# A change to a kernel

A Trainium2 kernel in raw Bass. Each change is traced through the code before it is run; then its result is given, and at the end why.

## The inputs

From the reference program:

~~~python
D_MODEL = 1024
BATCH = 1
SEQ = 512
DEPTH = 1
GRID_W = 64
CTX_LEN = 256
N_MIXERS = 2
N_A_LAYERS = (DEPTH + N_MIXERS - 1) // N_MIXERS
N_B_LAYERS = DEPTH // N_MIXERS
POOL_WINDOWS = (2, 4, 8, 16)
POOL_GROUPS = 4
POOL_GROUP_DIM = D_MODEL // POOL_GROUPS
NA_HEADS = 16
NA_HEAD_DIM = D_MODEL // NA_HEADS
WIN_H = 8
WIN_W = 16
COL_BAND = 2 * WIN_W
D_FF = 2816
CONV_W = 3
ADA_CHUNKS = 6
EPS = 1e-6
NEG_INF = -1e30
DEPTH_2 = 2
CHUNK = 64
Q_BLOCK = 128
N_HEADS = 16
HEAD_DIM = 64
D_ATT = N_HEADS * HEAD_DIM
SSM_GROUP = 16
D_SSM = D_MODEL
N_GROUPS = D_SSM // SSM_GROUP
STATE = 64
_FF_RAW = -(-8 * D_MODEL // 3)
D_FF_2 = -(-_FF_RAW // 256) * 256
N_FOX = (DEPTH_2 + 1) // 2
N_S5 = DEPTH_2 // 2
DT_MIN = 1e-3
DT_MAX = 1e-1
_drawn_inputs = setup_inputs
def setup_inputs(seed=0):
    out = dict(first_inputs(seed))
    for name, value in second_inputs(seed + 1).items():
        if name != "x":
            out[name + "_2"] = value
    return out
def setup_inputs(seed=0):
    import zlib
    import numpy as np
    out = dict(_drawn_inputs(seed))
    spreads = {}
    factors = {'ffn_conv_b': 3.846,
     'fox_q_gain_2': 4.061,
     'fox_k_gain_2': 4.102,
     's5_lam_re_2': 200.0,
     'mix_post_gain_2': 2.757,
     'ffn_post_gain_2': 3.717,
     's5_log_dt_2': 37.28,
     's5_lam_im_2': 34.456,
     's5_b_re_2': 48.048,
     's5_b_im_2': 48.224,
     's5_c_re_2': 48.864,
     's5_c_im_2': 48.12}
    for name, (base, spread) in spreads.items():
        noise = np.random.default_rng([zlib.crc32(name.encode()), seed]).standard_normal(out[name].shape)
        drawn = base * np.exp(spread * noise) if base else spread * noise
        out[name] = jnp.asarray(drawn.astype(out[name].dtype))
    for name, factor in factors.items():
        out[name] = (out[name] * factor).astype(out[name].dtype)
    return out
~~~

## The kernel

This version passes the check below. Parts that the changes do not touch are left out, as marked.

~~~python
from contextlib import ExitStack
import numpy as np
import concourse.bass as bass
from concourse import mybir
P = 128
F32 = mybir.dt.float32
F32R = mybir.dt.float32r
BF16 = mybir.dt.bfloat16
ALU = mybir.AluOpType
ACT = mybir.ActivationFunctionType
D = 1024
T = 512
TB = T // P
KT = D // P
# ... lines 15 to 24 left out
HEADS = 16
HD = D // HEADS
QB = T // P
NEG = -1e30
BLK = 8
NBLK = T // BLK
CH = 16
# ... lines 32 to 35 left out
HALF = T
# ... lines 37 to 46 left out
LEAD = 3
# ... lines 48 to 57 left out
S_QKG = S_V + KT
S_FO = S_QKG + 3 * KT
# ... lines 60 to 72 left out
        for first in (S_DN1, S_DN2, S_DN3):
# ... lines 74 to 82 left out
LAST = 5
# ... lines 84 to 86 left out
        self.eng, self.sem, self.n = eng, sem, 0
    def add(self, ins):
        ins.then_inc(self.sem, 1)
        self.n += 1
    def settle(self):
        self.eng.wait_ge(self.sem, self.n)
def build(nc, dram, out):
    with ExitStack() as ctx:
# ... lines 95 to 102 left out
        def sb(name, shape, dt=F32):
            return at(name, shape, dt, region(int(np.prod(shape)) * (2 if dt == BF16 else 4) // 4))
        def sem(name):
            return ctx.enter_context(nc.semaphore(name))
        xt = sb("xt", [TB, D])
        h_at = region(2 * KT * T)
        hh = at("hh", [KT, T], F32R, h_at)
        hl = at("hl", [KT, T], F32R, h_at + 4 * KT * T)
# ... lines 111 to 131 left out
        eps = sb("eps", [1])
        scrap = sb("scrap", [1])
        ident = sb("ident", [P])
        blk64 = sb("blk64", [P])
        ones_f = sb("ones_f", [P])
        ident_bf = sb("ident_bf", [P], BF16)
# ... lines 138 to 146 stand in the diff
        bias_a = sb("bias_a", [TB])
        std1 = sb("std1", [TB])
        std2 = sb("std2", [TB])
        rn1 = sb("rn1", [TB])
# ... lines 151 to 166 left out
        def in_hid(name, shape, dt, col):
            assert col + int(np.prod(shape)) <= HT * 2 * T, name
            return at(name, shape, dt, hid_at + 4 * col)
# ... lines 170 to 191 left out
        scale_bc = at("scale_bc", [D], F32, scr_at)
        band_f = in_h("band_f", [3, 4, BAND], F32, 0)
        rcnt = in_h("rcnt", [4, T + 2 * PAD], F32, KT * T)
        junk_x = in_h("junk_x", [D], F32, KT * T - D)
# ... lines 196 to 207 stand in the diff
        wf_hi = in_hid("wf_hi", [KT, P], F32R, FX + 2 * T)
# ... lines 209 to 221 stand in the diff
        KW = KPAD + P
        b_raw = in_h("b_raw", [2, PAIRS, CH], F32, 0)
        r_tab = in_h("r_tab", [2, 4, P], F32, 0)
        cc = in_h("cc", [2, PAIRS, CH], F32, D)
# ... lines 226 to 252 left out
        y_dram = nc.dram_tensor("y_scratch", (KT, P, T), F32, kind="Internal").ap()
        q_dram = nc.dram_tensor("q_scratch", (KT, P, 8, P), F32, kind="Internal").ap()
        bank = [ctx.enter_context(nc.psum_tensor(f"bank{i}", [P, T], F32)) for i in range(8)]
# ... lines 256 to 267 left out
        lo_done = sem("lo_done")
        slot_mm = sem("slot_mm")
# ... lines 270 to 314 left out
        dve_own = sem("dve_own")
# ... lines 316 to 339 left out
        z_ready = sem("z_ready")
        sel_done = sem("sel_done")
        sqh_done = sem("sqh_done")
        qf_done = sem("qf_done")
        hs_mm = sem("hs_mm")
        ln_done = sem("ln_done")
        hr_done = sem("hr_done")
# ... lines 347 to 352 stand in the diff
        pt_mm = sem("pt_mm")
        pth_done = sem("pth_done")
        pt_done = sem("pt_done")
        pv_mm = sem("pv_mm")
        o_done = sem("o_done")
# ... lines 358 to 383 left out
            return bank[BANK_B[q] + b]
        def vcols(name):
            return slice(VCOL[name], VCOL[name] + KT)
        def rows(g):
# ... lines 388 to 400 stand in the diff
        def h_view(h, q, b, half):
            tiles = h[:, 4 * half:4 * half + 4, :]
            if q == 3:
                return tiles.rearrange("p k (s j) -> p k s j", s=BLK)[:, :, :, CH * b:CH * b + CH]
            return tiles[:, :, P * b:P * b + P]
        def t_view(src, q):
            if q == 3:
                return src.rearrange("p (k j s) -> p k s j", k=4, s=BLK)
            return src.rearrange("p (k t) -> p k t", k=4)
# ... lines 410 to 418 left out
        def y_read(eng, i):
# ... lines 420 to 422 left out
            src = y_dram[i].rearrange("(s c) (g j) -> g c s j", c=CH, g=8)
# ... lines 424 to 427 left out
        def _(sp):
            def ring_free(n):
                if n >= RING:
                    sp.wait_ge(slot_mm, n - RING + 1)
            def load_fm(n, src):
                ring_free(n)
                sp.dma_start(raw[:, n % RING, :], src).then_inc(raw_full[n % RING], 16)
# ... lines 435 to 637 left out
        def _(act):
            own = Tally(act, act_own)
            def hi(n):
                if n >= SLOTS:
                    return
                act.wait_ge(raw_full[n % RING], RAW_LANDED[n])
                if n < S_UP1:
                    act.wait_ge(pool_ws, n + 1)
                act.activation(w_hi[:, n % RING, :], raw[:, n % RING, :], ACT.Copy).then_inc(hi_done, 1)
# ... lines 647 to 653 left out
            def squares_a(q, n_last):
                act.wait_ge(slot_mm, n_last + 1)
                for b in range(TB):
                    if b >= 2:
                        act.wait_ge(sqa_done, TB * q + b - 1)
                    act.activation(junk[:, b % 2, :], bank_a(q, b)[:, :], ACT.Square,
                                   scale=1 / 32, accum_out=ss_a[:, b:b + 1]).then_inc(sqa_done, 1)
            def evict_h(q, b):
                for h in range(2):
                    act.wait_ge(t_mm, 8 * q + 2 * b + h + 1)
                    src = bank_a(q, 2 * (b % 2) + h)[:, :]
                    act.activation(h_view(hh, q, b, h), t_view(src, q), ACT.Copy).then_inc(hh_done, 1)
            def boundary(q, first):
                for b in range(TB):
# ... lines 668 to 672 left out
                    act.activation(junk[:, b % 2, :], bank_b(q, b)[:, :], ACT.Square,
                                   scale=1 / 32, accum_out=ss_b[:, b:b + 1]).then_inc(sqb_done, 1)
# ... lines 675 to 691 left out
                    own.add(act.activation(junk_h[:, :], xt[:, b, :], ACT.Square, scale=1 / 32,
                                           accum_out=ss_x[:, b:b + 1]))
# ... lines 694 to 701 left out
            def out_half(q, b):
                act.wait_ge(t_mm, 8 * q + 2 * b + 1)
                src = bank_a(q, 2 * (b % 2))[:, :]
                act.activation(of[:, 0:4, P * b:P * b + P], src.rearrange("p (k t) -> p k t", k=4), ACT.Copy)\
                   .then_inc(of_act, 1)
            def conv_up(first, f, base):
                for j in range(HT):
# ... lines 709 to 713 left out
                    for s in range(2):
# ... lines 715 to 717 left out
                        act.activation(scr[:, 2 * s, :], bank[base + (2 * j + s) % 4][:, :], ACT.Identity,
                                       scale=convw[:, j, 4 * s + 1:4 * s + 2],
                                       bias=convw[:, j, 4 * s + 3:4 * s + 4]).then_inc(conv_mid, 1)
                    act.wait_ge(tap_done, 2 * j + 1)
                    act.activation(scr[:, 1, :], scr[:, 0, :], ACT.Gelu_apprx_tanh).then_inc(act_done, 1)
            def silu_up(first, f, base):
                for j in range(HT):
                    n = first + 2 * j
                    hi(n + LEAD)
                    act.wait_ge(slot_mm, n + 1)
# ... lines 728 to 731 left out
            def store_tables(i, b0):
# ... lines 733 to 737 left out
                for t in range(2):
                    act.activation(w1_new[:, t, :, :].rearrange(flat), bank[b0 + t][:, :], ACT.Copy).then_inc(w1_done, 1)
# ... lines 740 to 744 left out
            def down(q, first, t0=None):
                for idx in range(DNS):
# ... lines 747 to 751 left out
                    act.wait_ge(slot_mm, first + idx + 1)
# ... lines 753 to 760 left out
            def s5_small_functions(part):
                if part == 1:
                    act.wait_ge(s5_small, 16 * 12)
                    act.activation(s5s[:, 3, :], s5s[:, 2, :], ACT.Exp).then_inc(s5_act, 1)
                if part == 2:
                    act.wait_ge(s5_par, 1)
                    act.activation(s5s[:, 6, :], s5s[:, 4, :], ACT.Exp).then_inc(s5_act, 1)
# ... lines 768 to 771 left out
            def startup():
# ... lines 773 to 782 left out
                act.activation(vec_t[0:ADA_B, :], bank[0][0:ADA_B, 0:P], ACT.Copy).then_inc(vec_done, 1)
                act.wait_ge(xt_done, 2 * TB)
                for b in range(TB):
                    own.add(act.activation(junk_x[:, :], xt[:, b, :], ACT.Square, scale=1 / 32,
                                           accum_out=ss_x[:, b:b + 1]))
                    own.settle()
                act.activation(std2[:, :], ss_x[:, :], ACT.Sqrt, bias=eps[:, 0:1]).then_inc(std_x, 1)
                act.wait_ge(r_x, 1)
                act.wait_ge(xf_mm, 2 * TB)
                for b in range(TB):
                    act.activation(u[:, b, :], xt[:, b, :], ACT.Copy, scale=rn2[:, b:b + 1]).then_inc(xr_done, 1)
                act.wait_ge(band_done, 1)
                act.activation(band_hi[:, :, :, :], band_f[:, :, :, :], ACT.Copy).then_inc(bandh_done, 1)
                bc_copy(0, gpost, 2)
                bc_copy(1, gpre, 4)
                for n in range(2):
                    hi(S_POOL + n)
                act.wait_ge(bc_mm, 2)
                for b in range(TB):
                    act.wait_ge(u_done, b + 1)
                    act.activation(u_hi[:, b, :], u[:, b, :], ACT.Copy).then_inc(uh_done, 1)
                act.wait_ge(bandl_done, 1)
                for k in range(KT):
                    act.wait_ge(win_mm, k + 1)
                    act.activation(hh[:, k, :], bank[k][:, :], ACT.Copy).then_inc(vh_done, 1)
                bc_copy(2, gpost, 0)
                squares_a(0, S_POOL)
# ... lines 810 to 827 stand in the diff
                    src = (bank_b(1, b) if f == 0 else bank_a(1, b))[:, :].rearrange("p (j c) -> p j c", j=4)
                    act.activation(vo_hi[:, 4 * f + 1:4 * f + 5, P * b:P * b + P], src, ACT.Copy).then_inc(vv_hi, 1)
            def fox():
                for idx in range(KT):
                    hi(S_V + idx + LEAD)
                    if idx == 4:
                        act.wait_ge(wf_in, 16 * 8)
                        act.activation(wf_hi[:, :, :], wf_raw[:, :, :], ACT.Copy).then_inc(wf_split, 1)
# ... lines 836 to 839 left out
                act.wait_ge(z_ready, 1)
                lz = cums[0:CR, :]
                own.add(act.activation(lz, f_z[0:CR, :], ACT.Abs))
                own.settle()
                own.add(act.activation(lz, lz, ACT.Exp, scale=-1.0))
                own.settle()
                act.activation(lz, lz, ACT.Ln, bias=1.0).then_inc(f_act, 1)
# ... lines 847 to 886 stand in the diff
                squares_a(2, S_FO + 3)
                hi(S_UP2)
                boundary(2, S_UP2)
            def evict_u(i):
                act.wait_ge(slot_mm, S_S5I + i + 1)
                act.activation(us[:, i, :], bank[4 + i % 2][:, :], ACT.Copy).then_inc(ut_done, 1)
# ... lines 893 to 904 left out
            def high_y(i):
                act.wait_ge(y_in[i % 4], 16 * BLK * (i // 4 + 1))
                act.activation(hh[:, i, :], yfm[:, i, :], ACT.Copy).then_inc(yh_done, 1)
            def gate(m):
                act.wait_ge(slot_mm, S_GLU + m + 1)
# ... lines 910 to 969 left out
        def _(dve):
            own = Tally(dve, dve_own)
            def lo(n):
                if n >= SLOTS:
                    return
                dve.wait_ge(hi_done, n + 1)
                dve.tensor_tensor(w_lo[:, n % RING, :], raw[:, n % RING, :], w_hi[:, n % RING, :].bitcast(F32),
                                  ALU.subtract).then_inc(lo_done, 1)
# ... lines 978 to 993 left out
            def low_h(q, b):
                for h in range(2):
                    dve.wait_ge(hh_done, 8 * q + 2 * b + h + 1)
                    src = bank_a(q, 2 * (b % 2) + h)[:, :]
                    dve.tensor_tensor(h_view(hl, q, b, h), t_view(src, q), h_view(hh, q, b, h).bitcast(F32),
                                      ALU.subtract).then_inc(hl_done, 1)
            def out_half(q, b):
                dve.wait_ge(t_mm, 8 * q + 2 * b + 2)
                src = bank_a(q, 2 * (b % 2) + 1)[:, :]
                dve.tensor_copy(of[:, 4:8, P * b:P * b + P], src.rearrange("p (k t) -> p k t", k=4)).then_inc(of_dve, 1)
            def boundary(q, first):
                dve.wait_ge(ya_done, TB * (q + 1))
                for b in range(TB):
# ... lines 1007 to 1037 left out
                    for h in range(2):
                        cols = slice(HALF * h, HALF * h + HALF)
# ... lines 1040 to 1051 left out
            def two_dots(b):
                for t in range(2):
                    wt = ada[:, b, t * D:(t + 1) * D]
                    dot = dve.tensor_tensor_reduce(wt, wt, csil[:, :], 1.0, 0.0, ALU.mult, ALU.add,
                                                   accum_out=dots[:, 2 * b + t:2 * b + t + 1])
# ... lines 1057 to 1101 left out
            def silu_up(first, f, base):
                for j in range(HT):
# ... lines 1104 to 1106 left out
                    dve.wait_ge(slot_mm, n + 2)
# ... lines 1108 to 1128 left out
            def start_tables(t0):
                dve.wait_ge(slot_mm, S_DN1 if t0 == 0 else S_DN2)
# ... lines 1131 to 1171 left out
            def down(q, first, t0=None):
                if t0 is not None:
                    start_tables(t0)
                for idx in range(DNS):
                    lo(first + idx + LEAD)
                    if t0 is not None:
# ... lines 1178 to 1181 left out
                                tables(t0 + t)
                    if idx == DNS - TAIL:
                        break
                    if idx == HALF_DN - 1:
# ... lines 1186 to 1233 stand in the diff
                    cols = slice(P * b, P * b + P)
                    src = (bank_b(1, b) if f == 0 else bank_a(1, b))[:, :].rearrange("p (j c) -> p j c", j=4)
                    dve.tensor_tensor(vo_lo[:, 4 * f + 1:4 * f + 5, cols], src,
                                      vo_hi[:, 4 * f + 1:4 * f + 5, cols].bitcast(F32), ALU.subtract).then_inc(vv_done, 1)
            def forget():
                dve.wait_ge(f_mm, 1)
                z, lf, one, c = f_z[0:CR, :], f_lf[0:CR, :], f_one[0:CR, :], cums[0:CR, :]
                dve.tensor_scalar(z, bank[3][0:CR, :], bf_col[0:CR, 0:1], None, ALU.add).then_inc(z_ready, 1)
                own.add(dve.memset(one, 1.0))
                dve.wait_ge(z_ready, 1)
                ts(lf, z, 0.0, None, ALU.min)
                dve.wait_ge(f_act, 1)
                tt(lf, lf, c, ALU.subtract)
# ... lines 1247 to 1249 left out
                own.add(dve.tensor_copy(c_tab[0:CR, :], z))
# ... lines 1251 to 1255 left out
            def fox():
                own.add(dve.memset(bf_col[:, :], 0.0))
                dve.wait_ge(slot_mm, S_V)
                dve.memset(wf_raw[:, :, :], 0.0).then_inc(wf_zero, 1)
                own.add(dve.tensor_scalar(qk_gain[:, 0:1], vec[:, QK_GAIN:QK_GAIN + 1], HD ** -0.5, None, ALU.mult))
                own.add(dve.tensor_copy(qk_gain[:, 1:2], vec[:, QK_GAIN + 1:QK_GAIN + 2]))
                tt(selcol[0:CR, :], ident[0:CR, 0:HEADS], ident[0:CR, 2 * HEADS:3 * HEADS], ALU.add)
                for c in (HD, HD + 2 * HEADS):
                    tt(selcol[0:CR, :], selcol[0:CR, :], ident[0:CR, c:c + HEADS], ALU.add)
                dve.tensor_copy(sel[0:CR, :, :], selcol[0:CR, :].unsqueeze(2).to_broadcast([CR, HEADS, P]))\
                   .then_inc(sel_done, 1)
                for idx in range(KT):
                    lo(S_V + idx + LEAD)
                    if idx == 4:
                        dve.wait_ge(wf_split, 1)
                        dve.tensor_tensor(wf_lo[:, :, :], wf_raw[:, :, :], wf_hi[:, :, :].bitcast(F32), ALU.subtract)\
                           .then_inc(wf_split, 1)
                    if idx == 5:
                        values_low(0)
                values_low(1)
                forget()
                for i in range(-1, KT):
# ... lines 1278 to 1313 stand in the diff
                lo(S_UP2)
                boundary(2, S_UP2)
            def recurrence(i):
                p, x = i % 2, xs[:, i % 4, :, :, :].rearrange("p t r j -> p t (r j)")
# ... lines 1318 to 1329 left out
                own.add(dve.tensor_tensor(same[:, 1, :], same[:, 1, :], cross[:, 1, :], ALU.subtract))
                own.settle()
                for t in range(2):
                    for r in range(4):
                        cols = slice(NBLK * r, NBLK * r + NBLK)
# ... lines 1335 to 1346 left out
            def gate(m):
# ... lines 1348 to 1353 left out
                dve.tensor_tensor(z_lo[:, m, :], z, z_hi[:, m, :].bitcast(F32), ALU.subtract).then_inc(z_done, 1)
# ... lines 1355 to 1371 left out
            def startup():
# ... lines 1373 to 1385 left out
                dve.reciprocal(rn2[:, :], std2[:, :]).then_inc(r_x, 1)
# ... lines 1387 to 1450 left out
        def _(pool):
# ... lines 1452 to 1591 left out
        def _(pe):
            def passes(dst, w_h, w_l, r_h, r_l, first, last):
                pe.matmul(dst, w_h, r_h, start=first, stop=False, skip_group_check=True)
                pe.matmul(dst, w_h, r_l, start=False, stop=False, skip_group_check=True)
                return pe.matmul(dst, w_l, r_h, start=False, stop=last, skip_group_check=True)
            def fm_part(n, dst, rh, rl, k0, k1):
                s = n % RING
                for k in range(k0, k1):
                    mm = passes(dst, w_hi[:, s, P * k:P * k + P], w_lo[:, s, P * k:P * k + P], rh[:, k, :], rl[:, k, :],
                                k == 0, k == KT - 1)
                return mm
            def fm_slot(n, dst, rh, rl):
                pe.wait_ge(lo_done, n + 1)
                fm_part(n, dst, rh, rl, 0, KT).then_inc(slot_mm, 1)
# ... lines 1606 to 1611 left out
            def transpose_block(q, b):
                for h in range(2):
# ... lines 1614 to 1626 left out
                    for k in range(4):
                        cols = slice(P * (4 * h + k), P * (4 * h + k) + P)
                        src = xt[:, b, cols] if q == LAST else htok[:, b % 2, cols]
# ... lines 1630 to 1650 left out
            def half_fm(q, n, dst, half, k0, k1):
                s = n % RING
                def part(t):
# ... lines 1654 to 1744 left out
            def half_slot(n, idx, banks, before):
                pe.wait_ge(lo_done, n + 1)
# ... lines 1747 to 1751 left out
                mm.then_inc(slot_mm, 1)
            def startup():
# ... lines 1754 to 1764 left out
                pe.transpose(bank[0][0:ADA_B, 0:P], vec[:, 0:ADA_B], ident[:, :]).then_inc(vec_mm, 1)
# ... lines 1766 to 1770 left out
                for blk in range(TB):
# ... lines 1772 to 1775 left out
                    for k in range(KT):
                        cols = slice(P * k, P * k + P)
# ... lines 1778 to 1785 left out
                pe.wait_ge(lo_done, S_POOL + 1)
                for b in range(TB):
                    mm = pool_slot(0, b, bank_a(0, b)[:, :])
                mm.then_inc(slot_mm, 1)
                pe.wait_ge(lo_done, S_POOL + 2)
# ... lines 1791 to 1794 left out
                pe.sem_inc(slot_mm, 1)
# ... lines 1796 to 1800 left out
            def pool_slot(s, b, dst):
                cols = slice(P * b, P * b + P)
                for g in range(2):
                    for k in range(2):
                        w = slice(2 * P * (2 * g + k), 2 * P * (2 * g + k) + 2 * P)
                        mm = passes(dst[:, 2 * P * g:2 * P * g + 2 * P], hh[:, 4 * s + 2 * g + k, cols],
# ... lines 1807 to 1852 stand in the diff
                pe.wait_ge(vv_done, TB)
                for k in range(KT):
# ... lines 1855 to 1866 stand in the diff
                    kk = 2 * idx + k
                    for b in blocks:
                        mm = tm_part(n, k, b, bank_a(2, b)[:, :], vo_hi[:, kk, :], vo_lo[:, kk, :], kk == 0, kk == KT - 1)
                return mm
            def fox():
                def value_part(idx, k, blocks):
                    f, kk = idx // 4, 2 * (idx % 4) + k
                    for b in blocks:
                        dst = (bank_b(1, b) if f == 0 else bank_a(1, b))[:, :]
                        mm = tm_part(S_V + idx, k, b, dst, hh[:, kk, :], hl[:, kk, :], kk == 0, kk == KT - 1)
                    return mm
                pe.wait_ge(lo_done, S_V + 1)
# ... lines 1879 to 1882 left out
                pe.wait_ge(lo_done, S_V + 2)
# ... lines 1884 to 1887 left out
                for idx in range(2):
                    value_part(idx, 0, (2, 3))
                    value_part(idx, 1, (2, 3)).then_inc(slot_mm, 1)
                for idx in range(2, KT):
                    pe.wait_ge(lo_done, S_V + idx + 1)
                    value_part(idx, 0, range(TB))
                    value_part(idx, 1, range(TB)).then_inc(slot_mm, 1)
                forget_logits()
                for i in range(-1, KT):
                    n = S_QKG + 3 * (i + 1)
                    nxt = i + 1 if i + 1 < KT else None
                    if i == 0:
# ... lines 1900 to 1952 stand in the diff
                p = i % 2
                pe.wait_ge(ub_in[i % 2], 16 * (i // 2 + 1))
                pe.wait_ge(w1_in[p], 16 * (i // 2 + 1))
# ... lines 1956 to 1988 left out
            def glu_part(ms, k0, k1):
                pe.wait_ge(y_done, k1)
                for m in ms:
                    if k0 == 0:
                        pe.wait_ge(lo_done, S_GLU + m + 1)
# ... lines 1994 to 2000 left out
                    if k1 == KT:
                        mm.then_inc(slot_mm, 1)
            def s5():
# ... lines 2004 to 2032 left out
                for idx in range(4):
                    n = S_S5O + idx
                    pe.wait_ge(lo_done, n + 1)
# ... lines 2036 to 2124 left out
~~~

## The check

Each version is built for the chip and then run in the instruction-level simulator with its race detector on. The run must end, and the outputs must be finite and agree with the reference within bounds. A version can fail by a data race, a semaphore race, a deadlock, NaN or inf, wrong values, a read of memory that it has not written, or a refusal by the build. The simulator fills memory that was never written with NaN and refuses most reads of bytes that still belong to an earlier tile.

## Change 1, to the kernel above

~~~diff
--- before.py
+++ after.py
@@ -138,9 +138,9 @@
         causal = sb("causal", [P], BF16)
         qk_gain = sb("qk_gain", [2])
         bf_col = sb("bf_col", [1])
-        nmax = sb("nmax", [QB])
-        rsum = sb("rsum", [QB])
-        rinv = sb("rinv", [QB])
+        nmax = sb("nmax", [2 * QB])
+        rsum = sb("rsum", [2 * QB])
+        rinv = sb("rinv", [2 * QB])
         ss_a = sb("ss_a", [TB])
         ss_b = sb("ss_b", [TB])
         ss_x = sb("ss_x", [TB])
@@ -196,12 +196,17 @@
         band_hi = at("band_hi", [3, 4, BAND], F32R, whi_at + 4 * 2 * SW)
         band_lo = at("band_lo", [3, 4, BAND], F32R, raw_at + 4 * 2 * SW)
         NP_ = P * QB * (QB + 1) // 2
-        prob = in_hid("prob", [NP_], F32, 0)
-        pt_hi = in_hid("pt_hi", [NP_], F32R, NP_)
-        pt_lo = in_hid("pt_lo", [NP_], F32R, 2 * NP_)
-        vo_hi = in_hid("vo_hi", [KT + 1, T], F32R, 4 * D)
-        vo_lo = in_hid("vo_lo", [KT + 1, T], F32R, 4 * D + 9 * T)
-        FX = 4 * D + 18 * T
+        prob = in_hid("prob", [2, NP_], F32, 0)
+        pt_hi = in_hid("pt_hi", [2, NP_], F32R, 2 * NP_)
+        pt_lo = in_hid("pt_lo", [2, NP_], F32R, 4 * NP_)
+        f_z = in_hid("f_z", [T], F32, 0)
+        f_lf = in_hid("f_lf", [T], F32, T)
+        f_one = in_hid("f_one", [T], F32, 2 * T)
+        cums = in_hid("cums", [T], F32, 3 * T)
+        VX = 6 * NP_
+        vo_hi = in_hid("vo_hi", [KT + 1, T], F32R, VX)
+        vo_lo = in_hid("vo_lo", [KT + 1, T], F32R, VX + 9 * T)
+        FX = VX + 18 * T
         qk = in_hid("qk", [4, T], F32R, FX)
         qf = in_hid("qf", [2, T], F32, FX + 4 * T)
         wf_raw = in_hid("wf_raw", [KT, P], F32, FX)
@@ -209,13 +214,8 @@
         wf_lo = in_hid("wf_lo", [KT, P], F32R, FX + 4 * T)
         gsig = in_hid("gsig", [2, T], F32, FX + 6 * T)
         sq = in_hid("sq", [2, T], F32, FX + 8 * T)
-        hr = in_hid("hr", [2, T], F32, FX + 10 * T)
-        c_tab = in_hid("c_tab", [T], F32R, FX + 12 * T)
-        cums = in_hid("cums", [T], F32, FX + 13 * T)
-        f_z = in_hid("f_z", [T], F32, FX + 14 * T)
-        f_lf = in_hid("f_lf", [T], F32, FX + 15 * T)
-        f_one = in_hid("f_one", [T], F32, FX + 16 * T)
-        s_p = in_hid("s_p", [T], F32, FX + 17 * T)
+        hr = in_hid("hr", [2, T], F32, FX + 8 * T)
+        c_tab = in_hid("c_tab", [T], F32R, FX + 10 * T)
         sel = at("sel", [HEADS, P], F32R, scr_at)
         QW = NPW * CH
         KPAD = (BLK - 1) * CH
@@ -347,6 +347,7 @@
         qk_done = sem("qk_done")
         g_done = sem("g_done")
         s_mm = sem("s_mm")
+        s_bank = sem("s_bank")
         mx_done = sem("mx_done")
         exp_done = sem("exp_done")
         p_done = sem("p_done")
@@ -388,13 +389,25 @@
             return slice(STATE * (g % 2), STATE * (g % 2) + STATE)
         def by_half(g):
             return 4 * (g % 2) + g // 2
-        S_AT = [bank[2][:, 0:P], bank[3][:, 0:2 * P], bank[2][:, P:4 * P], bank[4][:, :]]
+        def s_at(h, qb):
+            return (bank[4 + h][:, 0:P], bank[6][:, 2 * P * h:2 * P * h + 2 * P], bank[4 + h][:, P:4 * P],
+                    bank[2 + h][:, :])[qb]
+        def t_at(h, kb):
+            return (bank[2 + h][:, :], bank[4 + h][:, 0:3 * P], bank[6][:, 2 * P * h:2 * P * h + 2 * P],
+                    bank[4 + h][:, 3 * P:4 * P])[kb]
+        def row_at(h, qb):
+            at_ = h if qb == 3 else 2 + 3 * h + qb
+            return slice(at_, at_ + 1)
+        WIDE, REST = [(0, 3), (1, 3)], [(0, 2), (1, 2), (0, 1), (1, 1), (0, 0), (1, 0)]
         P_AT = [0, P, 3 * P, 6 * P]
-        T_AT = [bank[5][:, :], bank[6][:, 0:3 * P], bank[3][:, 2 * P:4 * P], bank[6][:, 3 * P:4 * P]]
         PT_AT = [0, 4 * P, 8 * P, 7 * P]
-        T_PARTS = [(bank[3][:, 2 * P:4 * P], 8 * P, 2 * P), (bank[5][:, :], 0, 4 * P), (bank[6][:, :], 4 * P, 4 * P)]
-        PV_BANK = bank[7]
-        HS_BANK = [bank[5], bank[6]]
+        HS_BANK = [bank[7], bank[1]]
+        def pv_bank(jj, h):
+            return bank[7] if h == 0 else bank[1 if jj + 1 < KT else 5]
+        def t_parts(pt):
+            return [(bank[2][:, :], pt[:, 0, 0:4 * P]), (bank[3][:, :], pt[:, 1, 0:4 * P]),
+                    (bank[4][:, :], pt[:, 0, 4 * P:8 * P]), (bank[5][:, :], pt[:, 1, 4 * P:8 * P]),
+                    (bank[6][:, :].rearrange("p (h c) -> p h c", h=2), pt[:, :, 8 * P:10 * P])]
         CR = HD + 3 * HEADS
         def table_bank(q, t):
             return BANK_B[q] if t < 2 else 4 - BANK_B[q]
@@ -810,18 +823,24 @@
                 bc_copy(3, gpre, 4)
                 bc_copy(4, gsh, 6)
                 boundary(0, S_UP1)
-            def attend_exp(hd):
-                act.wait_ge(mx_done, hd + 1)
-                for qb in range(QB):
-                    w = P * (qb + 1)
-                    act.activation(prob[:, P_AT[qb]:P_AT[qb] + w], S_AT[qb], ACT.Exp,
-                                   bias=nmax[:, qb:qb + 1], accum_out=rsum[:, qb:qb + 1]).then_inc(exp_done, 1)
-            def attend_pt(hd):
-                act.wait_ge(pt_mm, hd + 1)
-                if hd:
-                    act.wait_ge(pv_mm, hd)
-                for b, c, w in T_PARTS:
-                    act.activation(pt_hi[:, c:c + w], b, ACT.Copy).then_inc(pth_done, 1)
+            def attend_exp(jj):
+                for part, heads in enumerate((WIDE, REST)):
+                    act.wait_ge(mx_done, 2 * jj + part + 1)
+                    for h, qb in heads:
+                        r = row_at(h, qb)
+                        act.activation(prob[:, h, P_AT[qb]:P_AT[qb] + P * (qb + 1)], s_at(h, qb), ACT.Exp,
+                                       bias=nmax[:, r], accum_out=rsum[:, r]).then_inc(exp_done, 1)
+            def attend_pt(jj):
+                if jj:
+                    act.wait_ge(pv_mm, jj)
+                for t, (src, dst) in enumerate(t_parts(pt_hi)):
+                    act.wait_ge(pt_mm, 5 * jj + t + 1)
+                    act.activation(dst, src, ACT.Copy).then_inc(pth_done, 1)
+            def head_scale(nxt, t):
+                act.wait_ge(hs_mm, 2 * nxt + t + 1)
+                act.activation(hr[:, t, :], HS_BANK[t][:, :], ACT.Ln, bias=eps[:, 0:1]).then_inc(ln_done, 1)
+                act.wait_ge(ln_done, 2 * nxt + t + 1)
+                act.activation(hr[:, t, :], hr[:, t, :], ACT.Exp, scale=-0.5).then_inc(hr_done, 1)
             def values_out(f, n):
                 act.wait_ge(slot_mm, n + 1)
                 for b in range(TB):
@@ -847,40 +866,29 @@
                 for i in range(-1, KT):
                     n = S_QKG + 3 * (i + 1)
                     nxt = i + 1 if i + 1 < KT else None
-                    if i >= 1:
-                        attend_pt(2 * i - 1)
                     if i >= 0:
-                        attend_exp(2 * i)
+                        attend_exp(i)
                     hi(n + LEAD)
                     if nxt is not None:
                         act.wait_ge(slot_mm, n + 1)
                         if nxt:
-                            act.wait_ge(hs_mm, 2 * nxt)
+                            act.wait_ge(qk_done, 2 * nxt)
                         act.activation(sq[:, 0, :], bank[0][:, :], ACT.Square).then_inc(sqh_done, 1)
-                    if i >= 0:
-                        attend_pt(2 * i)
+                    hi(n + 1 + LEAD)
                     if nxt is not None:
-                        hi(n + 1 + LEAD)
+                        head_scale(nxt, 0)
                         act.wait_ge(slot_mm, n + 2)
                         act.activation(sq[:, 1, :], bank[1][:, :], ACT.Square).then_inc(sqh_done, 1)
-                    else:
-                        hi(n + 1 + LEAD)
                     if i >= 0:
-                        attend_exp(2 * i + 1)
+                        attend_pt(i)
                     if nxt is not None:
+                        head_scale(nxt, 1)
                         hi(n + 2 + LEAD)
-                        for t in range(2):
-                            act.wait_ge(hs_mm, 2 * nxt + t + 1)
-                            act.activation(hr[:, t, :], HS_BANK[t][:, :], ACT.Ln, bias=eps[:, 0:1]).then_inc(ln_done, 1)
-                        for t in range(2):
-                            act.wait_ge(ln_done, 2 * nxt + t + 1)
-                            act.activation(hr[:, t, :], hr[:, t, :], ACT.Exp, scale=-0.5).then_inc(hr_done, 1)
                         act.wait_ge(slot_mm, n + 3)
                         if nxt >= 2:
-                            act.wait_ge(o_done, 2 * (nxt - 1))
+                            act.wait_ge(o_done, nxt - 1)
                         act.activation(gsig[:, nxt % 2, :], bank[0][:, :], ACT.Sigmoid).then_inc(g_done, 1)
                         act.preload_act_table_set("natural_log_exp_and_others")
-                attend_pt(2 * KT - 1)
                 prime(ACT.Sqrt)
                 for idx in range(5, KT):
                     hi(S_FO + idx)
@@ -1186,48 +1194,51 @@
                         early_half(q)
                 lo(first + DNS)
                 boundary(q, first + DNS)
-            def head_out(jj, head):
-                r = slice(HD * head, HD * head + HD)
-                dve.wait_ge(pv_mm, 2 * jj + head + 1)
+            def head_out(jj):
+                dve.wait_ge(pv_mm, jj + 1)
                 dve.wait_ge(g_done, jj + 1)
-                own.add(dve.tensor_tensor(s_p[r, :], PV_BANK[r, :], gsig[r, jj % 2, :], ALU.mult))
-                own.settle()
-                own.add(dve.tensor_copy(vo_hi[r, jj, :], s_p[r, :]))
-                own.settle()
-                dve.tensor_tensor(vo_lo[r, jj, :], s_p[r, :], vo_hi[r, jj, :].bitcast(F32), ALU.subtract)\
-                   .then_inc(o_done, 1)
-            def row_max(hd):
-                dve.wait_ge(s_mm, hd + 1)
-                for qb in (3, 0, 2, 1):
-                    own.add(dve.tensor_reduce(rinv[:, qb:qb + 1], S_AT[qb], mybir.AxisListType.X, ALU.max))
-                own.settle()
-                dve.tensor_scalar(nmax[:, :], rinv[:, :], -1.0, None, ALU.mult).then_inc(mx_done, 1)
-            def normalize(hd):
-                dve.wait_ge(exp_done, QB * (hd + 1))
-                own.add(dve.reciprocal(rinv[:, :], rsum[:, :]))
-                own.settle()
-                for qb in range(QB):
-                    pr = prob[:, P_AT[qb]:P_AT[qb] + P * (qb + 1)]
-                    dve.tensor_scalar(pr, pr, rinv[:, qb:qb + 1], None, ALU.mult).then_inc(p_done, 1)
-            def pt_split(hd):
-                for t, (b, c, w) in enumerate(T_PARTS):
-                    dve.wait_ge(pth_done, 3 * hd + t + 1)
-                    dve.tensor_tensor(pt_lo[:, c:c + w], b, pt_hi[:, c:c + w].bitcast(F32), ALU.subtract)\
-                       .then_inc(pt_done, 1)
+                z = gsig[:, jj % 2, :]
+                for h in range(2):
+                    r = slice(HD * h, HD * h + HD)
+                    own.add(dve.tensor_tensor(z[r, :], pv_bank(jj, h)[r, :], z[r, :], ALU.mult))
+                own.settle()
+                own.add(dve.tensor_copy(vo_hi[:, jj, :], z))
+                own.settle()
+                dve.tensor_tensor(vo_lo[:, jj, :], z, vo_hi[:, jj, :].bitcast(F32), ALU.subtract).then_inc(o_done, 1)
+            def row_max(jj):
+                for part, heads in enumerate((WIDE, REST)):
+                    dve.wait_ge(s_mm, 2 * jj + part + 1)
+                    for h, qb in heads:
+                        own.add(dve.tensor_reduce(rinv[:, row_at(h, qb)], s_at(h, qb), mybir.AxisListType.X, ALU.max))
+                    own.settle()
+                    r = slice(0, 2) if part == 0 else slice(2, 8)
+                    dve.tensor_scalar(nmax[:, r], rinv[:, r], -1.0, None, ALU.mult).then_inc(mx_done, 1)
+            def normalize(jj):
+                for part, heads in enumerate((WIDE, REST)):
+                    dve.wait_ge(exp_done, 2 * QB * jj + (2 if part == 0 else 2 * QB))
+                    r = slice(0, 2) if part == 0 else slice(2, 8)
+                    own.add(dve.reciprocal(rinv[:, r], rsum[:, r]))
+                    own.settle()
+                    for h, qb in heads:
+                        pr = prob[:, h, P_AT[qb]:P_AT[qb] + P * (qb + 1)]
+                        dve.tensor_scalar(pr, pr, rinv[:, row_at(h, qb)], None, ALU.mult).then_inc(p_done, 1)
+            def pt_split(jj):
+                for t, ((src, hi_), (_, lo_)) in enumerate(zip(t_parts(pt_hi), t_parts(pt_lo))):
+                    dve.wait_ge(pth_done, 5 * jj + t + 1)
+                    dve.tensor_tensor(lo_, src, hi_.bitcast(F32), ALU.subtract).then_inc(pt_done, 1)
             def copy_qk(nxt, t, n):
                 dve.wait_ge(sqh_done, 2 * nxt + t + 1)
                 dve.tensor_copy(qf[:, t, :], bank[t][:, :]).then_inc(qf_done, 1)
-            def make_qk(nxt):
-                for t in range(2):
-                    dve.wait_ge(qf_done, 2 * nxt + t + 1)
-                    dve.wait_ge(hr_done, 2 * nxt + t + 1)
-                    own.add(dve.scalar_tensor_tensor(qf[:, t, :], qf[:, t, :], qk_gain[:, t:t + 1], hr[:, t, :],
-                                                     ALU.mult, ALU.mult))
-                    own.settle()
-                    own.add(dve.tensor_copy(qk[:, 2 * t, :], qf[:, t, :]))
-                    own.settle()
-                    dve.tensor_tensor(qk[:, 2 * t + 1, :], qf[:, t, :], qk[:, 2 * t, :].bitcast(F32), ALU.subtract)\
-                       .then_inc(qk_done, 1)
+            def make_qk(nxt, t):
+                dve.wait_ge(qf_done, 2 * nxt + t + 1)
+                dve.wait_ge(hr_done, 2 * nxt + t + 1)
+                own.add(dve.scalar_tensor_tensor(qf[:, t, :], qf[:, t, :], qk_gain[:, t:t + 1], hr[:, t, :],
+                                                 ALU.mult, ALU.mult))
+                own.settle()
+                own.add(dve.tensor_copy(qk[:, 2 * t, :], qf[:, t, :]))
+                own.settle()
+                dve.tensor_tensor(qk[:, 2 * t + 1, :], qf[:, t, :], qk[:, 2 * t, :].bitcast(F32), ALU.subtract)\
+                   .then_inc(qk_done, 1)
             def values_low(f):
                 for b in range(TB):
                     dve.wait_ge(vv_hi, TB * f + b + 1)
@@ -1278,36 +1289,24 @@
                     n = S_QKG + 3 * (i + 1)
                     nxt = i + 1 if i + 1 < KT else None
                     if i >= 1:
-                        pt_split(2 * i - 1)
+                        head_out(i - 1)
                     if i >= 0:
-                        row_max(2 * i)
+                        row_max(i)
                     lo(n + LEAD)
                     if i >= 0:
-                        normalize(2 * i)
-                    if i >= 1:
-                        head_out(i - 1, 1)
+                        normalize(i)
                     if nxt is not None:
                         copy_qk(nxt, 0, n)
-                    if i >= 0:
-                        pt_split(2 * i)
                     lo(n + 1 + LEAD)
                     if nxt is not None:
+                        make_qk(nxt, 0)
                         copy_qk(nxt, 1, n + 1)
-                    if i == KT - 1:
-                        row_max(2 * i + 1)
-                        head_out(i, 0)
-                        normalize(2 * i + 1)
-                    elif i >= 0:
-                        head_out(i, 0)
-                        row_max(2 * i + 1)
+                    if i >= 0:
+                        pt_split(i)
+                    if nxt is not None:
                         lo(n + 2 + LEAD)
-                        normalize(2 * i + 1)
-                    else:
-                        lo(n + 2 + LEAD)
-                    if nxt is not None:
-                        make_qk(nxt)
-                pt_split(2 * KT - 1)
-                head_out(KT - 1, 1)
+                        make_qk(nxt, 1)
+                head_out(KT - 1)
                 for idx in range(5, KT):
                     lo(S_FO + idx)
                 early_half(2)
@@ -1807,46 +1806,50 @@
                                     hl[:, 4 * s + 2 * g + k, cols], w_hi[:, s, w], w_lo[:, s, w],
                                     g == 0 and k == 0, g == 1 and k == 1)
                 return mm
-            def scores(jj, head):
-                hd = 2 * jj + head
-                r = slice(HD * head, HD * head + HD)
-                cr = slice(HD * head, HD * head + 3 * HEADS)
+            def score_ops(jj, h, qb):
+                r, cr = slice(HD * h, HD * h + HD), slice(HD * h, HD * h + 3 * HEADS)
+                w, dst, qs = P * (qb + 1), s_at(h, qb), slice(P * qb, P * qb + P)
+                yield pe.matmul(dst, qk[r, 0, qs], qk[r, 2, 0:w], start=True, stop=False)
+                yield pe.matmul(dst, qk[r, 0, qs], qk[r, 3, 0:w], start=False, stop=False)
+                yield pe.matmul(dst, qk[r, 1, qs], qk[r, 2, 0:w], start=False, stop=False)
+                yield pe.matmul(dst, sel[cr, 2 * jj + h, :], c_tab[cr, 0:w], start=False, stop=False)
+                yield pe.matmul(dst[:, w - P:w], ident_bf[:, :], causal[:, :], start=False, stop=True)
+            def two_scores(jj, qb0, qb1):
+                for first, second in zip(score_ops(jj, 0, qb0), score_ops(jj, 1, qb1)):
+                    pass
+                return second
+            def scores(jj):
                 pe.wait_ge(qk_done, 2 * jj + 2)
-                if hd:
-                    pe.wait_ge(exp_done, QB * hd)
-                for qb in (3, 0, 2, 1):
-                    if qb == 1 and hd:
-                        pe.wait_ge(pt_done, 3 * (hd - 1) + 1)
-                    w = P * (qb + 1)
-                    dst, qs = S_AT[qb], slice(P * qb, P * qb + P)
-                    pe.matmul(dst, qk[r, 0, qs], qk[r, 2, 0:w], start=True, stop=False)
-                    pe.matmul(dst, qk[r, 0, qs], qk[r, 3, 0:w], start=False, stop=False)
-                    pe.matmul(dst, qk[r, 1, qs], qk[r, 2, 0:w], start=False, stop=False)
-                    pe.matmul(dst[:, w - P:w], ident_bf[:, :], causal[:, :], start=False, stop=False)
-                    mm = pe.matmul(dst, sel[cr, hd, :], c_tab[cr, 0:w], start=False, stop=True)
-                mm.then_inc(s_mm, 1)
-            def transposes(jj, head):
-                hd = 2 * jj + head
-                pe.wait_ge(p_done, QB * (hd + 1))
-                if hd:
-                    pe.wait_ge(pt_done, 3 * hd)
-                if head and jj + 1 < KT:
-                    pe.wait_ge(ln_done, 2 * (jj + 1) + 2)
-                for kb in range(QB):
+                if jj:
+                    pe.wait_ge(pt_done, 5 * jj)
+                two_scores(jj, 3, 3).then_inc(s_mm, 1)
+                two_scores(jj, 2, 1).then_inc(s_bank, 1)
+                two_scores(jj, 0, 2)
+                pe.wait_ge(s_bank, jj + 1)
+                two_scores(jj, 1, 0).then_inc(s_mm, 1)
+            def transposes(jj):
+                pe.wait_ge(p_done, 2 * QB * (jj + 1))
+                def block_row(h, kb):
                     for qb in range(kb, QB):
-                        mm = pe.transpose(T_AT[kb][:, P * (qb - kb):P * (qb - kb) + P],
-                                          prob[:, P_AT[qb] + P * kb:P_AT[qb] + P * kb + P], ident[:, :])
-                mm.then_inc(pt_mm, 1)
-            def values(jj, head):
-                hd = 2 * jj + head
-                pe.wait_ge(pt_done, 3 * (hd + 1))
-                if hd:
-                    pe.wait_ge(o_done, hd)
-                for kb in range(QB):
-                    c, w = PT_AT[kb], T - P * kb
-                    cols = slice(P * kb, P * kb + P)
-                    mm = passes(PV_BANK[:, P * kb:T], vo_hi[:, jj + 1, cols], vo_lo[:, jj + 1, cols],
-                                pt_hi[:, c:c + w], pt_lo[:, c:c + w], kb == 0, kb == QB - 1)
+                        at_ = P_AT[qb] + P * kb
+                        mm = pe.transpose(t_at(h, kb)[:, P * (qb - kb):P * (qb - kb) + P], prob[:, h, at_:at_ + P],
+                                          ident[:, :])
+                    return mm
+                block_row(0, 0).then_inc(pt_mm, 1)
+                block_row(1, 0).then_inc(pt_mm, 1)
+                for h in range(2):
+                    block_row(h, 1)
+                    block_row(h, 3).then_inc(pt_mm, 1)
+                block_row(0, 2)
+                block_row(1, 2).then_inc(pt_mm, 1)
+            def values(jj):
+                pe.wait_ge(pt_done, 5 * (jj + 1))
+                for h in range(2):
+                    for kb in range(QB):
+                        c, w = PT_AT[kb], T - P * kb
+                        cols = slice(P * kb, P * kb + P)
+                        mm = passes(pv_bank(jj, h)[:, P * kb:T], vo_hi[:, jj + 1, cols], vo_lo[:, jj + 1, cols],
+                                    pt_hi[:, h, c:c + w], pt_lo[:, h, c:c + w], kb == 0, kb == QB - 1)
                 mm.then_inc(pv_mm, 1)
             def forget_logits():
                 pe.wait_ge(wf_split, 2)
@@ -1855,12 +1858,9 @@
                     mm = passes(bank[3][:, :], wf_hi[:, k, :], wf_lo[:, k, :], hh[:, k, :], hl[:, k, :],
                                 k == 0, k == KT - 1)
                 mm.then_inc(f_mm, 1)
-            def head_sums(nxt):
-                if nxt == 0:
-                    pe.wait_ge(z_ready, 1)
-                for t in range(2):
-                    pe.wait_ge(sqh_done, 2 * nxt + t + 1)
-                    pe.matmul(HS_BANK[t][:, :], blk64[:, :], sq[:, t, :], start=True, stop=True).then_inc(hs_mm, 1)
+            def head_sum(nxt, t):
+                pe.wait_ge(sqh_done, 2 * nxt + t + 1)
+                pe.matmul(HS_BANK[t][:, :], blk64[:, :], sq[:, t, :], start=True, stop=True).then_inc(hs_mm, 1)
             def out_part(idx, blocks, last=False):
                 n = S_FO + idx
                 for k in range(2):
@@ -1900,53 +1900,46 @@
                         pe.wait_ge(sel_done, 3)
                         pe.wait_ge(ident_done, 2)
                     if i >= 0:
-                        scores(i, 0)
-                    if i >= 1:
-                        values(i - 1, 1)
+                        scores(i)
                     if nxt is None:
-                        pe.wait_ge(qf_done, 2 * KT)
-                        pe.wait_ge(g_done, KT)
-                        for idx in range(2):
-                            pe.wait_ge(lo_done, S_FO + idx + 1)
-                            pe.wait_ge(o_done, 4 * idx + 4)
-                            out_part(idx, (0, 1))
-                        transposes(i, 0)
-                        scores(i, 1)
-                        values(i, 0)
-                        pe.wait_ge(lo_done, S_FO + 3)
-                        pe.wait_ge(o_done, 12)
-                        out_part(2, (0, 1))
-                        transposes(i, 1)
-                        continue
+                        break
                     if nxt:
                         pe.wait_ge(g_done, nxt)
                     else:
                         pe.wait_ge(vv_done, 2 * TB)
+                        pe.wait_ge(z_ready, 1)
                     fm_slot(n, bank[0][:, :], hh, hl)
+                    pe.wait_ge(lo_done, n + 2)
+                    if nxt:
+                        pe.wait_ge(ln_done, 2 * nxt)
+                    fm_part(n + 1, bank[1][:, :], hh, hl, 0, 4)
+                    if i >= 1:
+                        pe.wait_ge(o_done, i)
+                    head_sum(nxt, 0)
+                    fm_part(n + 1, bank[1][:, :], hh, hl, 4, KT).then_inc(slot_mm, 1)
                     if i >= 0:
-                        transposes(i, 0)
-                    if nxt:
-                        pe.wait_ge(qf_done, 2 * nxt)
-                        pe.wait_ge(sqh_done, 2 * nxt)
-                    fm_slot(n + 1, bank[1][:, :], hh, hl)
-                    if i >= 0:
-                        values(i, 0)
-                        scores(i, 1)
-                    head_sums(nxt)
-                    pe.wait_ge(qf_done, 2 * nxt + 1)
+                        transposes(i)
+                    pe.wait_ge(qf_done, 2 * nxt + 2)
+                    head_sum(nxt, 1)
                     fm_slot(n + 2, bank[0][:, :], hh, hl)
                     if i >= 0:
-                        transposes(i, 1)
+                        pe.wait_ge(ln_done, 2 * nxt + 2)
+                        values(i)
                 fox_out()
             def fox_out():
-                pe.wait_ge(exp_done, 2 * KT * QB)
+                pe.wait_ge(qf_done, 2 * KT)
+                pe.wait_ge(g_done, KT)
+                pe.wait_ge(ln_done, 2 * KT)
                 for idx in range(3):
-                    out_part(idx, (2,))
-                values(KT - 1, 1)
+                    pe.wait_ge(lo_done, S_FO + idx + 1)
+                    pe.wait_ge(o_done, 2 * idx + 2)
+                    out_part(idx, (0, 1))
+                transposes(KT - 1)
+                values(KT - 1)
                 for idx in range(3):
-                    out_part(idx, (3,)).then_inc(slot_mm, 1)
+                    out_part(idx, (2, 3)).then_inc(slot_mm, 1)
                 pe.wait_ge(lo_done, S_FO + 4)
-                pe.wait_ge(o_done, 2 * KT)
+                pe.wait_ge(o_done, KT)
                 out_part(3, range(TB)).then_inc(slot_mm, 1)
                 tail(2, range(S_FO + 4, S_FO + KT), 0, KT, lambda k: vo_hi[:, k, :], lambda k: vo_lo[:, k, :])
             def states(i):
~~~

### Trace

1. Diff in order.
   - `nmax`, `rsum`, `rinv` grow to 8 columns.
   - `prob`, `pt_hi`, `pt_lo` hold two heads. `f_z`, `f_lf`, `f_one`, `cums` move over `prob`, `vo_hi`/`vo_lo` move to `VX`, `hr` moves over `sq`, `c_tab` moves to FX+10T, and `s_p` goes.
   - `s_bank` is a new semaphore.
   - Bank maps: scores and transposes use banks 2-6, `HS_BANK = [bank[7], bank[1]]`, and `pv_bank` gives bank 7 for head 0 and bank 1 (bank 5 for the last pair) for head 1.
   - ACT: `attend_exp`, `attend_pt`, `head_scale` work per pair, with a new loop order.
   - DVE: `head_out`, `row_max`, `normalize`, `pt_split`, `make_qk` work per pair, with a new loop order.
   - PE: interleaved scores, transposes, values, `head_sum`, and a new loop and `fox_out`.

2. Space in `hid`. NP_ = 128·4·5/2 = 1280, so VX = 7680, FX = 7680 + 18·512 = 16896, and `c_tab` ends at 16896 + 11·512 = 22528. The old top was 4096 + 9216 + 18·512 = 22528, which passed the same assert. It fits exactly.

3. Do the `f_*` tables get overwritten by `prob` too early? They fill columns 0-2047 of `prob`'s 2560. The first `prob` write waits `mx_done` 1. That increment follows `own.settle()` in `row_max(0)`, later on DVE than `forget()`, and `scores(0)` follows `sel_done` 3. The printed accesses are therefore ordered; lines 1247-1255 are partly left out.

4. Does `hr` over `sq` clash? Ln writes `hr[:, t]` after `hs_mm` 2·nxt+t+1, when the matmul has read `sq[:, t]`. The next Square waits `qk_done` 2·nxt, which follows both `make_qk` reads of the previous pair. This alias closes.

5. Scores and row tiles. Head 0 uses rows 0-63 and head 1 rows 64-127, which may run together, and the Trainium skill's PSUM page bars different row tiles from one bank at once. Pair targets are (2,3), (4,6), (4,5), (6,5). Bank 6 passes from head 1 in the second pair to head 0 in the fourth, and `pe.wait_ge(s_bank, jj + 1)` stands between. Banks 4 and 5 keep their row tile, so the bar holds. The last matmul of a group covers only `dst[:, w - P:w]`, but the other columns already hold their full sum.

6. Transposes and splits. `row_at` gives 0, 1 for qb 3 and 2-7 for the rest, all distinct. `transposes` waits `p_done` 8(jj+1), after all eight Exps. `pt_mm` fires for banks 2, 3, 4, 5, 6, the order of `t_parts`. Columns kb 1 at 4P, kb 3 at 7P and kb 2 at 8P match `PT_AT`. The next scores wait `pt_done` 5·jj, so banks 2-6 are free by then.

7. Deadlock? Trip i = -1: PE `fm_slot` leads to Square 0; `head_sum(0,0)` leads to Ln and Exp on ACT; `make_qk(0,0)` and then `copy_qk(0,1)` on DVE give `qf_done` 2, which releases `head_sum(0,1)`. Trip i = 0: exp, normalize and the transposes precede `attend_pt(0)`, then `head_scale(1,1)`, then `ln_done` 4, then `values(0)`. No cycle appears in these trips.

8. Bank 7. `values(i-1)` writes it for head 0 and `head_out(i-1)` reads it. The next writer is `head_sum(nxt, 0)`, which comes after `pe.wait_ge(o_done, i)`. That increment ends `head_out(i-1)`, so bank 7 is held until read.

9. Bank 1. `pv_bank(jj, 1)` is bank 1 whenever jj + 1 < 8. `head_out(i-1)` reads rows 64-127 of it in `dve.tensor_tensor(z[r, :], pv_bank(jj, h)[r, :], z[r, :], ALU.mult)`. The next PE writer is `fm_part(n + 1, bank[1][:, :], hh, hl, 0, 4)`, and it stands before `pe.wait_ge(o_done, i)`. Does an earlier wait order it after that read?
   Trip i = 1, nxt = 2, n = S_QKG + 6. PE has issued `values(0)` with `pv_mm` 1; DVE then begins `head_out(0)`. PE's waits up to the write are:
   - `qk_done` 4: set by `make_qk(1, 1)`, the end of DVE's trip 0, before `head_out(0)`.
   - `pt_done` 5: `pt_split(0)`, also trip 0.
   - `s_bank` 2: PE's own increment.
   - `g_done` 2: ACT's sigmoid for nxt = 1, which has no `o_done` wait because nxt < 2.
   - `lo_done` n+1 and n+2: slots n and n+1 were handled by `lo(n'+LEAD)` and `lo(n'+1+LEAD)` with n' = n-3, in DVE's trip 0.
   - `ln_done` 4: ACT's `head_scale(1, ·)` in trip 0.
   None follows `head_out(0)`. The suspicion stands.

10. A middle trip, i = 4, nxt = 5: `g_done` 5 comes from the sigmoid for nxt = 4, which waited `o_done` 3, that is `head_out(2)`. `head_out(3)` gives `o_done` 4, which nothing before the bank 1 write awaits; PE asks for it four k-tiles too late. The last such trip is i = 6; at i = 7 the loop breaks.

11. Can the intervening `scores(i)` and `fm_slot(n, ...)` stand in for a wait? They only take PE time; no edge leads from DVE to PE. The Trainium skill's overview says engines run in parallel and synchronize only through semaphores, and its PSUM page counts a TensorE write against a VectorE access in one bank and quadrant as a collision. The first `fm_part` matmul has `k == 0`, thus start, and would overwrite the head 1 values.

12. Remaining places. `gsig[:, nxt % 2, :]` is rewritten only after `o_done` nxt-1. `vo_hi[:, jj, :]` held values used by pair jj-1, finished before `pv_mm` jj+1. `pt_hi` waits `pv_mm` jj. In `fox_out`, the last pair uses bank 5 after `pt_done` 40. These are ordered.

13. Forecast: the first fault expected is the unordered pair on bank 1 in trip i = 1, PE's K-projection write against DVE's read in `head_out(0)`. The missing edge is independent of schedule, so a race detector should report it; no earlier build or deadlock fault emerged from the printed lines.

Verdict before the run: it fails with a data race (chance of passing: 5 in 100).

### Result

The version failed with a data race.

~~~text
PsumBankConflict: PSUM bank conflict (core 0): PE WRITE(bank1) and the earlier DVE READ(bank1) both use PSUM bank 1, partitions 64-95, and nothing orders them: the earlier instruction is DVE instruction #616 and engine PE is only synchronized with DVE instructions through #614.
Prior Instruction I-4066 : DVE TensorTensor out=[dt.float32@gsig_142_set+65536:[[1024, 64], [1, 512]]] in=[dt.float32@bank1_set+32768:[[512, 64], [1, 512]], dt.float32@gsig_142_set+65536:[[1024, 64], [1, 512]]] op=AluOpType.mult  update:S[dve_own]++1
Current Instruction I-10084 :  PE Matmult wait:S[ln_done]>=4 out=[dt.float32@bank1_set:[[512, 128], [1, 512]]] in=[dt.float32r@hh_50_set:[[4096, 128], [1, 512]], dt.float32r@w_hi_54_set+3072:[[5120, 128], [1, 128]]] start_tensor_calc=True stop_tensor_calc=False tile_size=(128, 128) tile_position=(0, 0) 
~~~

## Trying a fix

Step 9 found it: Matmult I-10084, with `ln_done` >= 4, starts slot n+1 in bank 1; DVE #616 is `head_out(0)`, beyond the ordered #614. The `o_done` wait must precede that write. `fox_out` likely repeats the slip: `out_part` starts before `head_out(6)` is awaited.

~~~diff
--- before.py
+++ after.py
@@ -1913,7 +1913,7 @@
                     if nxt:
                         pe.wait_ge(ln_done, 2 * nxt)
-                    fm_part(n + 1, bank[1][:, :], hh, hl, 0, 4)
                     if i >= 1:
                         pe.wait_ge(o_done, i)
+                    fm_part(n + 1, bank[1][:, :], hh, hl, 0, 4)
                     head_sum(nxt, 0)
                     fm_part(n + 1, bank[1][:, :], hh, hl, 4, KT).then_inc(slot_mm, 1)
@@ -1931,4 +1931,5 @@
                 pe.wait_ge(g_done, KT)
                 pe.wait_ge(ln_done, 2 * KT)
+                pe.wait_ge(o_done, KT - 1)
                 for idx in range(3):
                     pe.wait_ge(lo_done, S_FO + idx + 1)
~~~

`o_done` i ends `head_out(i - 1)`, so both bank readers finish before the projection starts, and bank 7 stays covered. `head_out(i - 1)` needs only `pv_mm` i and `g_done` i, both issued in earlier trips, so no cycle arises. In `fox_out`, `o_done` 7 follows `values(6)`. What remains is a fault in left-out lines or in row-tile ordering that the first conflict hid. Chance of passing: 83 in 100.

The patched version passed the check.

The run confirms that the patched version passes the whole check; it was not run on a chip. The first hunk cures the fault and gives up the overlap of four k-tiles with `head_out(i - 1)`. The second guesses at the left-out `bank_a`: no run tested it alone, so its need is unproven. It gives up the overlap of the first `out_part` writes with `head_out(6)` and makes the loop's `o_done` waits, at most 6, redundant.

## Why change 1 failed

The deciding rule is the message's: accesses by two engines to one bank on the same partitions, here 64-95, need an ordering. In the earlier kernel bank 1 held no head product: `PV_BANK` was bank 7, and `values` waited `o_done` before it wrote there.

On a chip an overlap would collide or overwrite. Yet the scores and a whole `fm_slot` come between, and the read came earlier in this run, so harm is unclear.

The trace in hindsight. The forecast was right. Step 9 decided it, and step 10's middle trip recounts correctly. Step 12 is incomplete: for `fox_out` it tested bank 5, not the `out_part(idx, (0, 1))` writes, where the first waits only `o_done` 2 and `g_done` 8 reaches only `o_done` 6; the left-out `bank_a` decides whether that is a fault. Step 11's "no edge leads from DVE to PE" is too broad: `scores(i)` waits for `qk_done` and `pt_done` and `fm_slot` waits for `lo_done`, all set by DVE, but none of these increments comes after `head_out(i-1)`, as step 9 had listed. Step 3 rested partly on left-out lines. The failing run settled the bank 1 question; the pass shows that the check finds no other fault in the patched version, but it cannot tell whether the second hunk removed a second race, in `fox_out`.

To carry over. When a change gives a PSUM bank a second use, find the next writer after each read and check that some wait, direct or through another engine, orders the writer's first access to that bank and quadrant after the read, including in the code after the loop.
